# A change to a kernel

A Trainium2 kernel in raw Bass. Each change is traced through the code before it is run; then its result is given, and at the end why.

## The inputs

From the reference program:

~~~python
D_MODEL = 1024
BATCH = 1
SEQ = 512
DEPTH = 2
CHUNK = 64
EPS = 1e-6
D_FF = 2816
SSD_HEADS = 8
SSD_HEAD_DIM = 64
SSD_INNER = SSD_HEADS * SSD_HEAD_DIM
SSD_GROUPS = 2
SSD_STATE = 128
SSD_CONV = 4
SSD_XBC = SSD_INNER + 2 * SSD_GROUPS * SSD_STATE
SSD_HPG = SSD_HEADS // SSD_GROUPS
S5_WIDTH = 512
S5_GROUP = 16
S5_GROUPS = S5_WIDTH // S5_GROUP
S5_STATE = 64
ATT_HEADS = 8
ATT_HEAD_DIM = 64
ATT_WIDTH = ATT_HEADS * ATT_HEAD_DIM
LEFT_CHUNKS = 8
BAND_CHUNKS = LEFT_CHUNKS + 1
BAND = BAND_CHUNKS * CHUNK
MAX_REL = 128
POOL_WINDOWS = (2, 4, 8, 16)
POOL_GROUPS = len(POOL_WINDOWS)
POOL_WIDTH = 512
POOL_GROUP = POOL_WIDTH // POOL_GROUPS
POOL_MAX = max(POOL_WINDOWS)
EVEN_IN = SSD_INNER + SSD_XBC + SSD_HEADS + S5_WIDTH
EVEN_OUT = SSD_INNER + S5_WIDTH
ODD_IN = 3 * ATT_WIDTH + POOL_WIDTH
ODD_OUT = ATT_WIDTH + POOL_WIDTH
N_EVEN = (DEPTH + 1) // 2
N_ODD = DEPTH // 2
DEPTH_2 = 1
HEAD_DIM = 64
N_HEADS = 8
DILATED_GROUPS = ((128, 1), (512, 4), (2048, 16))
def setup_inputs(seed=0):
    out = dict(first_inputs(seed))
    for name, value in second_inputs(seed + 1).items():
        if name != "x":
            out[name + "_2"] = value
    return out
def setup_inputs(seed=0):
    import zlib
    import numpy as np
    out = dict(_drawn_inputs(seed))
    spreads = {}
    factors = {'ssd_conv_b': 2.951,
     'ssd_d': 6.791,
     's5_a_re': 64.0,
     's5_b_re': 2.771,
     's5_b_im': 2.811,
     's5_c_re': 2.834,
     's5_c_im': 2.799,
     's5_b_glu': 8.0,
     'attn_q_norm': 8.0,
     'attn_k_norm': 8.0,
     'attn_rel_bias': 8.0,
     'conv_b_2': 8.0,
     'conv_ln_g_2': 8.0,
     'conv_ln_b_2': 31.849,
     'ln1_b_2': 2.768,
     'ln2_b_2': 2.884}
    for name, (base, spread) in spreads.items():
        noise = np.random.default_rng([zlib.crc32(name.encode()), seed]).standard_normal(out[name].shape)
        drawn = base * np.exp(spread * noise) if base else spread * noise
        out[name] = jnp.asarray(drawn.astype(out[name].dtype))
    for name, factor in factors.items():
        out[name] = (out[name] * factor).astype(out[name].dtype)
    return out
~~~

## The kernel

This version passes the check below. Parts that the changes do not touch are left out, as marked.

~~~python
from contextlib import ExitStack
import numpy as np
import concourse.bass as bass
from concourse import mybir
F32 = mybir.dt.float32
F32R = mybir.dt.float32r
ALU = mybir.AluOpType
ACT = mybir.ActivationFunctionType
AX = mybir.AxisListType
P = 128
S = 512
D = 1024
DC = D // P
# ... lines 14 to 18 left out
RAW = 4
SPLIT = 2
TT = S // P
HD = 64
NEG = -1e30
# ... lines 24 to 28 left out
class Unit:
    def __init__(self, kc, src, x, k0, bank, start=True, stop=True):
        self.kc, self.src, self.x, self.k0 = kc, src, x, k0
        self.bank, self.start, self.stop = bank, start, stop
class Stage:
    def __init__(self, bodies, units, chunks, banks):
        self.bodies, self.units, self.chunks, self.banks = bodies, units, chunks, banks
        self.base = None
        self.begun = False
        self.tokens = {}
class StageSems(ExitStack):
    def __init__(self):
        super().__init__()
        self.handles = []
# ... lines 43 to 45 left out
def stage(f):
    def run(co, *args, **kwargs):
        co.begin()
        f(co, *args, **kwargs)
        co.end()
    return run
class Core:
    def __init__(self, nc, ctx, dram):
# ... lines 54 to 56 left out
        self.X = self.sb("X", [P, DC, S])
        self.Hh = self.sb("Hh", [P, DC, S], F32R)
        self.Hl = self.sb("Hl", [P, DC, S], F32R)
        self.raw = [self.sb(f"raw{j}", [P, HALF * P]) for j in range(RAW)]
        self.wh = [self.sb(f"wh{j}", [P, HALF * P], F32R) for j in range(SPLIT)]
        self.wl = [self.sb(f"wl{j}", [P, HALF * P], F32R) for j in range(SPLIT)]
        self.RS = self.sb("RS", [P, S])
        self.SS = self.sb("SS", [P, S])
        self.ones = self.sb("ones", [P, P])
        self.cols = self.sb("cols", [P, dram["cols"].shape[1]])
        self.mats = self.sb("mats", [P, 4, P])
        self.ident, self.triu, self.heads, self.swap = (self.mats[:, k, :] for k in range(4))
        self.M8 = self.sb("M8", [P, S5G])
        self.skew = self.sb("skew", [P, 40])
        self.PS = ctx.enter_context(nc.psum_tensor("PS", [P, 8, 512], F32))
        self.raw_in = [self.sem(f"raw_in{j}") for j in range(RAW)]
        self.hi_ready = self.sem("hi_ready")
        self.lo_ready = self.sem("lo_ready")
# ... lines 75 to 98 left out
        stage.base = self.stages[-1].base + RAW * self.stages[-1].bodies if self.stages else 0
# ... lines 100 to 109 left out
    def load(self, sp, st, ahead=0):
# ... lines 111 to 113 left out
        first = 2 if ahead else 1
# ... lines 115 to 120 left out
    def split_hi(self, act, st, i, j):
        kw = st.units[j].kc * P
        act.wait_ge(self.raw_in[j], 16 * (st.base // RAW + 1) + 16 * i)
        act.wait_ge(self.unit_done, st.base + j + 1 + RAW * i)
        self.nc.scalar.activation(self.wh[j % SPLIT][:, 0:kw], self.raw[j][:, 0:kw], ACT.Copy).then_inc(self.hi_ready, 1)
    def split_lo(self, dve, st, i, j):
        kw = st.units[j].kc * P
        dve.wait_ge(self.hi_ready, st.base + j + 1 + RAW * i)
        self.nc.vector.tensor_sub(self.wl[j % SPLIT][:, 0:kw], self.raw[j][:, 0:kw],
                                  self.wh[j % SPLIT][:, 0:kw].bitcast(F32)).then_inc(self.lo_ready, 1)
    def multiply(self, pe, st, bank_free, operand=None, after=0, between=None, chunk_ready=None):
        per = RAW // st.chunks
        def token_unit(i, j):
            tokens, bank, lag = st.tokens[i]
            xh, xl = st.units[j].x
            pe.wait_ge(self.lo_ready, st.base + j + 1 + RAW * i)
            for kk in range(2):
                wh, wl = (t[j % SPLIT][:, kk * S:(kk + 1) * S] for t in (self.wh, self.wl))
# ... lines 139 to 149 left out
        def turn(i, begun=0):
            for j, u in enumerate(st.units):
# ... lines 152 to 163 left out
                for k in range(u.kc):
                    if chunk_ready and j == 0:
                        pe.wait_ge(chunk_ready, k + 1)
                    wh = self.wh[j % SPLIT][:, k * P:(k + 1) * P]
                    wl = self.wl[j % SPLIT][:, k * P:(k + 1) * P]
                    first, last = u.start and k == 0, u.stop and k == u.kc - 1
# ... lines 170 to 188 left out
    def following(self, st):
        k = self.stages.index(st) + 1
        return self.stages[k] if k < len(self.stages) and self.stages[k].begun else None
    def begin_next(self, pe, st, chunk_ready, bank_read, summed):
        nxt = self.following(st)
        if nxt is not None:
            self.begin_stage(pe, nxt, chunk_ready, bank_read, summed)
    def begin_stage(self, pe, nxt, chunk_ready, bank_read, summed=None, summed_at=0):
# ... lines 197 to 200 left out
    def begin_unit(self, pe, nxt, j, chunks, bank_read=None, chunk_ready=None, first=True, last=True):
# ... lines 202 to 207 left out
        for n, k in enumerate(chunks):
            if chunk_ready:
                pe.wait_ge(chunk_ready, k + 1)
            wh = self.wh[j % SPLIT][:, k * P:(k + 1) * P]
            wl = self.wl[j % SPLIT][:, k * P:(k + 1) * P]
# ... lines 213 to 219 left out
    def wait_units(self, eng, st, i, c, part=None):
        per = RAW // st.chunks
        j = c * per + (per - 1 if part is None else part)
        eng.wait_ge(self.unit_done, SPLIT + st.base + j + 1 + RAW * i)
    def run(self, eng, st, split, read, early=None, unrolled=False, middle=None, middle_at=RAW - 1, ahead=False,
# ... lines 225 to 260 left out
        nxt = self.following(st) if follow else None
# ... lines 262 to 276 left out
def feed(co, name, x=None):
# ... lines 278 to 284 left out
def copy_stage(co, st, reads, scaled=False, loads=()):
    nc = co.nc
    name = co.tag("copy")
    bank_free = co.sem(f"{name}_bank_free")
    arrived = co.soft_sem(f"{name}_arrived") if loads else None
    scale = Scale(co) if scaled and not st.begun else None
    with nc.Block() as block:
# ... lines 292 to 306 left out
        def _(act):
            act.sem_inc(bank_free, 4)
            def read(i, c):
                if reads and reads(i, c)[0] == "act":
                    co.wait_units(act, st, i, c)
                    reads(i, c)[1](one(co.PS, c)).then_inc(bank_free, 1)
            co.run(act, st, co.split_hi, read, (lambda: scale.act(act)) if scale else None)
        @block.vector
        def _(dve):
            def read(i, c):
                if reads and reads(i, c)[0] == "dve":
                    co.wait_units(dve, st, i, c)
                    reads(i, c)[1](one(co.PS, c)).then_inc(bank_free, 1)
            co.run(dve, st, co.split_lo, read, (lambda: scale.dve(dve)) if scale else None)
def plan_ffn(co, k):
# ... lines 322 to 324 left out
        Unit(DC, lambda i, j=j: gu[bass.ds(RAW * i + j, 1)].rearrange("o p n -> p (o n)"), x, 0, j) for j in range(RAW)
    ], 2, 2))
    down = co.plan(Stage(DC // 2, [
# ... lines 328 to 331 left out
class Residual:
    def __init__(self, co, ctx, st, banks, alpha, beta, gain, SQ=None, split=True):
        name = co.tag("res")
        self.co, self.st, self.banks, self.alpha, self.beta, self.gain, self.split = co, st, banks, alpha, beta, gain, split
        self.SQ = SQ or co.sb(f"{name}_sq", [P, 2, 1, S], ctx=ctx)
        self.bank_free, self.rounded, self.squared, self.added, self.parted = (
            co.sem(f"{name}_{s}") for s in ("bank_free", "rounded", "squared", "added", "parted"))
        self.scale = Scale(co) if gain is not None and co.following(st) is not None else None
    def begin_next(self, pe):
        def bank_read(pe, bank):
            if self.banks <= bank:
                pe.wait_ge(self.bank_free, self.st.banks + DC - RAW + bank - self.banks + 1)
        def summed(pe):
            if self.scale:
                pe.wait_ge(self.added, 2 + DC)
                self.scale.pe(pe)
        self.co.begin_next(pe, self.st, self.parted, bank_read, summed)
    def dve(self, dve, i, c):
        co, v = self.co, self.co.nc.vector
        n = self.st.chunks * i + c
        co.wait_units(dve, self.st, i, c)
        x, ps = co.X[:, n, :], co.PS[:, self.banks + c, :]
        a, b = (x, ps) if self.beta == 1.0 else (ps, x)
        v.scalar_tensor_tensor(x, a, self.alpha * self.beta, b, ALU.mult, ALU.add).then_inc(self.bank_free, 1)
        if self.split:
            if n > 0:
                self.part(dve, n - 1)
            if n == DC - 1:
                self.part(dve, n)
    def part(self, dve, n):
        co, v = self.co, self.co.nc.vector
        x, hi, lo = co.X[:, n, :], co.Hh[:, n, :].bitcast(F32), co.Hl[:, n, :]
        dve.wait_ge(self.rounded, n + 1)
        if self.gain is None:
            v.tensor_sub(lo, x, hi).then_inc(self.parted, 1)
        else:
            k = self.gain + n
            v.scalar_tensor_tensor(lo, x, co.cols[:, k:k + 1], hi, ALU.mult, ALU.subtract).then_inc(self.parted, 1)
    def act(self, act, i, c):
        co = self.co
        n = self.st.chunks * i + c
        if self.split:
            act.wait_ge(self.bank_free, self.st.banks + n + 1)
            k = self.gain
            scale = 1.0 if k is None else co.cols[:, k + n:k + n + 1]
            co.nc.scalar.activation(co.Hh[:, n, :], co.X[:, n, :], ACT.Copy, scale=scale).then_inc(self.rounded, 1)
        if self.gain is not None:
            act.wait_ge(self.added, n + 1)
            co.nc.scalar.activation(self.SQ[:, c % 2], one(co.X, n), ACT.Square).then_inc(self.squared, 1)
    def pool(self, pool):
        co = self.co
        if self.gain is None:
            return
        pool.sem_inc(self.added, 1)
        co.nc.gpsimd.memset(co.SS[:], 0.0).then_inc(self.added, 1)
        st = self.st
        def turn(i):
            for c in range(st.chunks):
                n = st.chunks * i + c
                pool.wait_ge(self.squared, n + 1)
                pool.wait_ge(self.added, n + 2)
                co.nc.gpsimd.tensor_add(co.SS[:].unsqueeze(1), co.SS[:].unsqueeze(1), self.SQ[:, c % 2]).then_inc(self.added, 1)
# ... lines 394 to 413 stand in the diff
        g, X = self.co.nc.gpsimd, self.co.X
        def add(to, a, b, sem, count):
# ... lines 416 to 542 stand in the diff
        self.co = co
        self.summed, self.meaned, self.rooted, self.ready = (
            co.sem(f"{name}_{s}") for s in ("summed", "meaned", "rooted", "ready"))
    def pe(self, pe):
        co = self.co
        co.nc.tensor.matmul(co.PS[:, 7, :], co.ones[:], co.SS[:], start=True, stop=True).then_inc(self.summed, 1)
    def act(self, act):
        act.wait_ge(self.meaned, 1)
        self.co.nc.scalar.activation(self.co.RS[:], self.co.RS[:], ACT.Sqrt).then_inc(self.rooted, 1)
    def dve(self, dve):
        co = self.co
        dve.wait_ge(self.summed, 1)
        co.nc.vector.tensor_scalar(co.RS[:], co.PS[:, 7, :], 1.0 / D, EPS, ALU.mult, ALU.add).then_inc(self.meaned, 1)
        dve.wait_ge(self.rooted, 1)
        co.nc.vector.reciprocal(co.RS[:], co.RS[:]).then_inc(self.ready, 1)
        dve.wait_ge(self.ready, 1)
def rs1(co):
    return co.RS[:].unsqueeze(1)
@stage
def ffn(co, up, down, half, alpha, gain, normed=True, split=True, keep=None, cols=None, norm=None):
    nc = co.nc
    assert half == 1.0 or alpha == 1.0
    with ExitStack() as ctx:
# ... lines 566 to 568 left out
        SG = co.sb(f"{name}_sg", [P, 2, 1, S], ctx=ctx)
        T = co.sb(f"{name}_t", [P, 2, 1, S], ctx=ctx)
        UR = co.sb(f"{name}_ur", [P, 2, 1, S], ctx=ctx)
        for u in down.units:
            u.x = (Gh, Gl)
        gate_read, banks_free, gated, product, rounded, g_ready = (
            co.sem(f"{name}_{s}") for s in ("gate_read", "banks_free", "gated", "product", "rounded", "g_ready"))
        kept = co.soft_sem(f"{name}_kept") if keep is not None else None
        tables = S5Tables(co, co.sb("s5_extra", [P, 1600], ctx=ctx), cols) if cols else None
        scale = Scale(co) if normed and not up.begun else None
        if norm:
# ... lines 580 to 586 stand in the diff
        block = ctx.enter_context(nc.Block())
        @block.sync
        def _(sp):
            if tables:
                tables.load(sp)
            co.load(sp, up, RAW - 1 if scale is None and up is co.stages[0] else 0)
            co.load(sp, down)
            if norm:
                for c in range(DC):
                    sp.wait_ge(res.biased, c + 1)
                    sp.dma_start(co.dram["out"][c * P:(c + 1) * P, :], co.X[:, c, :]).then_inc(out_stored, 16)
                sp.wait_ge(out_stored, 16 * DC)
        @block.tensor
        def _(pe):
# ... lines 601 to 603 left out
            if norm:
                co.multiply(pe, down, res.bank_free, (g_ready, [HALF, FC] * 2),
                            between=lambda n: res.pe(pe, n // 2) if n % 2 else None)
                res.pe_tail(pe)
            else:
                co.multiply(pe, down, res.bank_free, (g_ready, [HALF, FC] * 2))
                res.begin_next(pe)
        @block.gpsimd
        def _(pool):
# ... lines 613 to 616 left out
            res.pool(pool)
            if keep is not None:
                for n in range(DC):
                    pool.wait_ge(res.bank_free, 2 + n + 1)
                    pool.dma_start(keep[:, n, :], co.X[:, n, :]).then_inc(kept, 16)
                pool.wait_ge(kept, 16 * DC)
        @block.scalar
        def _(act):
            def read(i, c):
                n = 2 * i + c
                if normed:
                    act.wait_ge(gate_read, n + 1)
                    nc.scalar.activation(SG[:, c], SG[:, c], ACT.Silu).then_inc(gated, 1)
                else:
                    co.wait_units(act, up, i, c, 0)
                    nc.scalar.activation(SG[:, c], one(co.PS, 2 * c), ACT.Silu).then_inc(gated, 1)
                act.wait_ge(*((product, n + 1) if normed else (banks_free, 2 + n + 1)))
                nc.scalar.activation(one(Gh, n), T[:, c], ACT.Copy).then_inc(rounded, 1)
                if tables:
# ... lines 636 to 643 stand in the diff
        @block.vector
        def _(dve):
            dve.sem_inc(banks_free, 2)
            dve.sem_inc(res.bank_free, 2)
            def read(i, c):
                n = 2 * i + c
                if normed:
                    co.wait_units(dve, up, i, c, 0)
                    nc.vector.tensor_mul(SG[:, c], one(co.PS, 2 * c), rs1(co)).then_inc(gate_read, 1)
# ... lines 653 to 655 left out
                    dve.wait_ge(banks_free, 2 + n + 1)
                    nc.vector.tensor_mul(T[:, c], UR[:, c], SG[:, c]).then_inc(product, 1)
                else:
                    co.wait_units(dve, up, i, c, 1)
                    dve.wait_ge(gated, n + 1)
                    nc.vector.tensor_mul(T[:, c], one(co.PS, 2 * c + 1), SG[:, c]).then_inc(banks_free, 1)
                dve.wait_ge(rounded, n + 1)
                nc.vector.tensor_sub(one(Gl, n), T[:, c], one(Gh, n).bitcast(F32)).then_inc(g_ready, 1)
                if tables:
# ... lines 665 to 672 stand in the diff
                    dve.wait_ge(tables.restored, 16)
                res.dve(dve, i, c)
            co.run(dve, down, co.split_lo, add, unrolled=True, middle=(lambda: res.scale.dve(dve)) if res.scale else None)
@stage
def add_stage(co, st, alpha, gain, split=True):
    nc = co.nc
    with ExitStack() as ctx:
        res = Residual(co, ctx, st, 0, alpha, 1.0, gain, split=split)
        block = ctx.enter_context(nc.Block())
# ... lines 682 to 685 left out
        def _(pe):
            co.multiply(pe, st, res.bank_free)
            res.begin_next(pe)
        @block.gpsimd
        def _(pool):
            res.pool(pool)
        @block.scalar
        def _(act):
            co.run(act, st, co.split_hi, lambda i, c: res.act(act, i, c), unrolled=True,
                   middle=(lambda: res.scale.act(act)) if res.scale else None, ahead=st.begun)
        @block.vector
        def _(dve):
            dve.sem_inc(res.bank_free, 4)
            co.run(dve, st, co.split_lo, lambda i, c: res.dve(dve, i, c), unrolled=True,
                   middle=(lambda: res.scale.dve(dve)) if res.scale else None, ahead=st.begun)
# ... lines 701 to 707 stand in the diff
            co.load(sp, st, RAW - 1)
        @block.tensor
# ... lines 710 to 728 stand in the diff
    st = co.stages[0]
    with ExitStack() as ctx:
        SQ = co.sb("enter_sq", [P, DC, S], ctx=ctx)
        loaded, rounded, squared, added, parted = (co.sem(f"enter_{s}") for s in (
            "loaded", "rounded", "squared", "added", "parted"))
        arrived = [co.sem(f"enter_arrived{c}") for c in range(DC)]
        scale = Scale(co)
        block = ctx.enter_context(nc.Block())
        @block.sync
        def _(sp):
            sp.dma_start(co.cols[:], d["cols"]).then_inc(loaded, 16)
            co.load_unit(sp, st, 0, 0)
            for c in range(DC):
                sp.dma_start(co.X[:, c, :], d["xT"][c * P:(c + 1) * P, :]).then_inc(arrived[c], 16)
# ... lines 743 to 750 left out
        def _(pool):
            nc.gpsimd.memset(co.ones[:], 1.0).then_inc(added, 1)
        @block.tensor
        def _(pe):
            pe.sem_inc(co.unit_done, SPLIT)
            def summed(pe):
                pe.wait_ge(added, DC)
                scale.pe(pe)
            co.begin_stage(pe, st, parted, lambda pe, bank: None, summed, 1)
        @block.scalar
        def _(act):
            def square(c):
                nc.scalar.activation(SQ[:, c], co.X[:, c], ACT.Square).then_inc(squared, 1)
# ... lines 764 to 778 left out
        def _(dve):
            v = nc.vector
            def add(c):
                dve.wait_ge(squared, c + 1)
                dve.wait_ge(added, c)
                v.tensor_add(co.SS[:], SQ[:, 0] if c == 1 else co.SS[:], SQ[:, c]).then_inc(added, 1)
# ... lines 785 to 802 left out
class StepSizes:
    def __init__(self, co, DT, AT, W, cols):
        self.co, self.DT, self.AT, self.W, self.cols = co, DT, AT, W, cols
        self.ready, self.exped, self.pooled, self.filled = (
            co.sem(f"dt_{s}") for s in ("ready", "exped", "pooled", "filled"))
        self.steps = 0
        self.rows = [W[:, n, :] for n in range(6)]
# ... lines 810 to 825 left out
        a.activation(self.rows[1], self.rows[1], ACT.Exp, scale=-1.0).then_inc(self.exped, 1)
# ... lines 827 to 865 left out
        co.sem(f"ein_{s}") for s in ("bank_free", "dt_bank_free", "u_taken", "z_taken", "z_active", "taken", "tapped0",
                                     "tapped", "activated", "cols_done", "cols_read", "x_done", "x_read", "cb_done",
                                     "diagonal", "cb_read", "cut_off"))
# ... lines 869 to 1035 left out
class S5Tables:
    def __init__(self, co, EX, cols):
        self.co, self.cols = co, cols
# ... lines 1039 to 1042 left out
        self.rows = [self.SP[:, k, :] for k in range(16)]
# ... lines 1044 to 1191 left out
    def wrap(self, dve, R, W, last=None):
# ... lines 1193 to 1236 left out
    def inputs(self, dve):
# ... lines 1238 to 1242 left out
        X, Y = (t.rearrange("p (g i) -> p g i", i=16) for t in (self.T1, self.T2))
# ... lines 1244 to 1282 left out
def states_and_heads(co, U, YL, GD, DRIVE, OUT, TOE, V, AT, AC, XDT, CB, XC, Z, cols):
    nc = co.nc
    d = co.dram
    with ExitStack() as ctx:
        SEG = co.sb("sh_seg", [P, 3, TRI], ctx=ctx)
        SB = co.sb("sh_s", [P, 2, 8, NB + 1], ctx=ctx)
        SQ = YL[:].rearrange("p c l b -> p c (l b)")
# ... lines 1290 to 1295 left out
        YB = lambda q: DRIVE[:, 8 * q:8 * q + 4, :].rearrange("p g n -> p (g n)")
# ... lines 1297 to 1319 left out
        def _(pe):
            mm = nc.tensor.matmul
# ... lines 1322 to 1402 left out
        def _(act):
# ... lines 1404 to 1420 left out
            def square(c):
                act.wait_ge(gated, c + 1)
                act.wait_ge(out_done, c + 1)
                nc.scalar.activation(SQ[:, c, :], XC[:, c, :], ACT.Square).then_inc(squared, 1)
            def power(h):
                act.wait_ge(seg_ready, h + 1)
                for t in range(TT - 1):
                    m = nc.scalar.activation(SEG[:, h % 3, OFF[t]:OFF[t] + S - (t + 1) * P],
                                             co.PS[:, 4 + h % 2, (t + 1) * P:], ACT.Exp,
                                             bias=AC[:, 64 + 8 * t + h:65 + 8 * t + h])
# ... lines 1431 to 1525 left out
def finish_halves(co, st, Y, YB, T, SQ, M, cols):
    nc = co.nc
    gain = cols["ssd_norm"]
    nxt = co.following(st)
# ... lines 1530 to 1534 left out
        (squared, summed, rooted, inverted, g_rounded, g_parted, normed, rounded, parted, bank_free, gates, gated) = (
            co.sem(f"fin_{s}") for s in ("squared", "summed", "rooted", "inverted", "g_rounded", "g_parted", "normed",
                                         "rounded", "parted", "bank_free", "gates", "gated"))
# ... lines 1538 to 1619 left out
            def part(c):
                src = Y[:, c, :] if c < 4 else YB[:, c - 4, :]
                dve.wait_ge(rounded, c + 1)
                v.tensor_sub(M[1][:, c, :], src, M[0][:, c, :].bitcast(F32)).then_inc(parted, 1)
# ... lines 1624 to 1643 left out
def to_buffer(co, buf, func=ACT.Copy):
# ... lines 1645 to 1651 left out
    first = feed(co, "ein_u")
# ... lines 1653 to 1655 left out
def even_mixer(co, plan, cols, gain):
# ... lines 1657 to 1659 left out
    with ExitStack() as ctx:
        U = co.sb("U", [P, 4, BL, NB], ctx=ctx)
        YL = co.sb("YL", [P, 4, BL, NB], ctx=ctx)
# ... lines 1663 to 1667 left out
        with ExitStack() as inner:
            DTV = co.sb("DTV", [P, S], ctx=inner)
            AT = co.sb("AT", [P, S], ctx=inner)
            AC = co.sb("AC", [P, 96], ctx=inner)
# ... lines 1672 to 1691 left out
    def __init__(self, co, UU, POOLED, PB, RC):
        self.co, self.UU, self.POOLED, self.PB, self.RC = co, UU, POOLED, PB, RC
        self.pooling = co.sem("pooling")
# ... lines 1695 to 1717 left out
        SQ = co.sb("oi_sq", [P, 2, S], ctx=ctx)
# ... lines 1719 to 1721 left out
        bank_free, u_ready, spread, copied, taken, squared, summed, scaled, rooted, inverted, normed, stored = (
            co.sem(f"oi_{s}") for s in ("bank_free", "u_ready", "spread", "copied", "taken", "squared", "summed", "scaled",
                                        "rooted", "inverted", "normed", "stored"))
# ... lines 1725 to 1777 left out
            def scale(k):
                dve.wait_ge(summed, k + 1)
                if k >= 2:
                    dve.wait_ge(normed, k - 1)
                of_q = k < 4
                v.tensor_scalar(R[:, k % 2, :], co.PS[:, 4 + k % 2, :], 1.0 if of_q else 1.0 / HD,
                                HD * EPS if of_q else EPS, ALU.mult, ALU.add).then_inc(scaled, 1)
# ... lines 1785 to 1817 left out
def chunk_attend(co, QK, V, BIAS, M, POOLED, PW, cols):
# ... lines 1819 to 1821 left out
    with ExitStack() as ctx:
        SC = co.sb("ca_sc", [P, 3, 2, S], ctx=ctx)
        PT = co.sb("ca_pt", [P, 2, 2, S], ctx=ctx)
        ST = co.sb("ca_st", [P, 3, 4, 2], ctx=ctx)
# ... lines 1826 to 1832 left out
        width = lambda k: (steps[k][1] + 1) * P
# ... lines 1834 to 1944 left out
def window_attend(co, QKV, MASK, PTA, PTB, OH, OL, scale, nxt):
# ... lines 1946 to 1948 left out
    with ExitStack() as ctx:
        SC = co.sb("wa_sc", [P, 3, 2, S], ctx=ctx)
        ST = co.sb("wa_st", [P, 3, 4, 2], ctx=ctx)
        scored, masked, negated, powered, inverted, normed, turned, copied, weighted, out_hi, out_lo = (
            co.sem(f"wa_{s}") for s in ("scored", "masked", "negated", "powered", "inverted", "normed", "turned", "copied",
                                        "weighted", "out_hi", "out_lo"))
# ... lines 1955 to 2079 left out
    st = feed(co, "oin")
    st.tokens = {3: (lambda t: slice(t * P, (t + 1) * P), 0, 0)}
    return st, feed(co, "oout")
def odd_mixer(co, plan, cols, gain):
# ... lines 2084 to 2086 left out
    with ExitStack() as ctx:
# ... lines 2088 to 2090 left out
        POOLED = co.sb("POOLED", [P, 4, S], ctx=ctx)
        PW = co.sb("PW", [P, 4, P], ctx=ctx)
        with ExitStack() as tmp:
            UU = co.sb("UU", [P, 4, S], ctx=tmp)
            PB = co.sb("PB", [P, 1, S], ctx=tmp)
            RC = co.sb("RC", [P, 4, 16], ctx=tmp)
# ... lines 2097 to 2104 left out
WINDOW = 2 * P + 4
# ... lines 2106 to 2109 left out
    first, step = 3 - r, WINDOW - 3 + r
    return MASK[:, first:first + 2 * step].rearrange("p (a b) -> p a b", a=2)[:, :, 0:2 * P]
class Convolution:
    def __init__(self, co, U, CV, cols):
        self.co, self.U, self.CV, self.cols = co, U, CV, cols
        self.done = 0
# ... lines 2116 to 2135 left out
        zeroed, bank_free, opened, gated, taken, cosines, sines, done, tapped = (
            co.sem(f"rope_{s}") for s in ("zeroed", "bank_free", "opened", "gated", "taken", "cosines", "sines", "done",
                                          "tapped"))
# ... lines 2139 to 2224 left out
    st = {n: feed(co, n) for n in ("hin", "hin_gate")}
# ... lines 2226 to 2234 left out
def gates_and_norm(co, st, GT, CV, CH, CL, cols):
    nc = co.nc
    gain, bias, width = cols["conv2_g"], cols["conv2_lb"], 4 * P
    with ExitStack() as ctx:
        SQ = co.sb("gn_sq", [P, 4, S], ctx=ctx)
        MR = co.sb("gn_mr", [P, 2, S], ctx=ctx)
        mean, root = MR[:, 0, :], MR[:, 1, :]
        (bank_free, summed, meaned, centered, squared, scaled, rooted, normed, biased, rounded, parted) = (
            co.sem(f"gn_{s}") for s in ("bank_free", "summed", "meaned", "centered", "squared", "scaled", "rooted",
                                        "normed", "biased", "rounded", "parted"))
# ... lines 2245 to 2250 left out
            def total(j):
                if j == RAW:
                    for c in range(4):
                        pe.wait_ge(squared, c + 1)
                        m = nc.tensor.matmul(co.PS[:, 5, :], co.ones[:], SQ[:, c, :], start=c == 0, stop=c == 3)
                    m.then_inc(summed, 1)
# ... lines 2257 to 2341 left out
            def read(i, c):
                act.wait_ge(added, 2 * i + c + 1)
                nc.scalar.activation(one(M[0], 2 * i + c), A[:, c], ACT.Copy).then_inc(rounded, 1)
# ... lines 2345 to 2348 left out
            def read(i, c):
                co.wait_units(dve, st, i, c)
                nc.vector.tensor_mul(A[:, c], one(co.PS, 2 * c), one(GT, 2 * i + c)).then_inc(first, 1)
                nc.vector.tensor_mul(B[:, c], one(co.PS, 2 * c + 1), one(GT, 8 + 2 * i + c)).then_inc(banks_free, 1)
                dve.wait_ge(banks_free, 2 + 2 * i + c + 1)
                nc.vector.tensor_add(A[:, c], A[:, c], B[:, c]).then_inc(added, 1)
                dve.wait_ge(rounded, 2 * i + c + 1)
                nc.vector.tensor_sub(one(M[1], 2 * i + c), A[:, c], one(M[0], 2 * i + c).bitcast(F32)).then_inc(done, 1)
            co.run(dve, st, co.split_lo, read)
def hybrid_mixer(co, st, cols):
    nc = co.nc
    CV = co.X[:, 0:4, :]
    with ExitStack() as ctx:
        OH = co.sb("OH", [P, 4, S], F32R, ctx)
        OL = co.sb("OL", [P, 4, S], F32R, ctx)
        with ExitStack() as inner:
            QKV = co.sb("QKV", [P, 36, S], ctx=inner)
            MASK = co.sb("MASK", [P, MW], ctx=inner)
            with ExitStack() as tmp:
                U = co.sb("conv_u", [P, 4, S + TAPS - 1], ctx=tmp)
# ... lines 2369 to 2532 left out
~~~

## The check

Each version is built for the chip and then run in the instruction-level simulator with its race detector on. The run must end, and the outputs must be finite and agree with the reference within bounds. A version can fail by a data race, a semaphore race, a deadlock, NaN or inf, wrong values, a read of memory that it has not written, or a refusal by the build. The simulator fills memory that was never written with NaN and refuses most reads of bytes that still belong to an earlier tile.

## Change 1, to the kernel above

~~~diff
--- before.py
+++ after.py
@@ -394,20 +394,24 @@
         with pool.Fori(0, st.bodies) as i:
             turn(i)
 class NormedResidual:
-    EARLY, SUM, VAR = 3, 6, 7
-    def __init__(self, co, st, banks, alpha, beta, gain, bias, rows, parts=None, early_at=EARLY):
-        self.co, self.st, self.banks, self.alpha, self.beta = co, st, banks, alpha, beta
-        self.gain, self.bias, self.parts = gain, bias, parts
-        self.early_at = early_at
-        self.KR, self.SQA, self.mean, self.root = rows[0:4]
-        self.D, self.SQ = rows[4:6], rows[6:8]
+    SUM, VAR, SHIFT, ROOT, COPY = 6, 7, 4, 5, 0
+    KNOWN = 4
+    SQUARES = {4: (0, 1, 4), 5: (2, 3, 5), 6: (6,), 7: (7,)}
+    ORDER = (0, 1, 4, 2, 3, 5, 6, 7)
+    def __init__(self, co, st, banks, alpha, beta, gain, bias, rows, parts=None, by_pool=()):
+        assert beta == 1.0
+        self.co, self.st, self.banks, self.alpha = co, st, banks, alpha
+        self.gain, self.bias, self.parts, self.by_pool = gain, bias, parts, by_pool
+        self.KR, self.SQA, self.EB, self.SQ = rows[0], rows[1], rows[4], rows[6:8]
+        self.e, self.e2, self.var, self.root, self.rs = (rows[2][:, 4 * k:4 * k + 4] for k in range(5))
+        self.minus, self.spare = rows[2][:, 20:21], rows[2][:, 21:22]
         name = co.tag("nr")
-        (self.bank_free, self.early, self.late, self.guessed, self.shifted, self.squared, self.gathered, self.summed,
-         self.meaned, self.spread, self.rooted, self.scaled, self.centered, self.normed, self.biased, self.rounded,
-         self.parted) = (
+        (self.bank_free, self.known, self.early, self.late, self.guessed, self.ahead, self.shifted, self.squared,
+         self.gathered, self.summed, self.spread, self.rooted, self.scaled, self.copied, self.centered, self.own,
+         self.normed, self.biased, self.rounded, self.parted) = (
             co.sem(f"{name}_{s}") for s in (
-                "bank_free", "early", "late", "guessed", "shifted", "squared", "gathered", "summed", "meaned", "spread",
-                "rooted", "scaled", "centered", "normed", "biased", "rounded", "parted"))
+                "bank_free", "known", "early", "late", "guessed", "ahead", "shifted", "squared", "gathered", "summed",
+                "spread", "rooted", "scaled", "copied", "centered", "own", "normed", "biased", "rounded", "parted"))
     def updated(self, eng, n):
         eng.wait_ge(self.bank_free, self.st.banks + n + 1)
     def pool(self, pool):
@@ -416,127 +420,173 @@
             if count:
                 pool.wait_ge(sem, count)
             g.tensor_add(to, a, b).then_inc(sem, 1)
-        def gather(n):
-            pool.wait_ge(self.squared, n + 1)
-            if n == 1:
+        def gather(k):
+            pool.wait_ge(self.squared, k + 1)
+            if k == 1:
                 add(self.SQA, self.SQ[0], self.SQ[1], self.gathered, 0)
-            elif n > 1:
-                add(self.SQA, self.SQA, self.SQ[n % 2], self.gathered, n - 1)
+            else:
+                add(self.SQA, self.SQA, self.SQ[k % 2], self.gathered, k - 1)
         SSA, SSB = self.co.SS[:], self.co.RS[:]
+        g.memset(self.minus, -float(self.KNOWN)).then_inc(self.known, 1)
         self.updated(pool, 1)
         add(SSA, X[:, 0, :], X[:, 1, :], self.early, 0)
         self.updated(pool, 2)
         add(SSA, SSA, X[:, 2, :], self.early, 1)
+        self.updated(pool, 3)
+        pool.wait_ge(self.early, 2)
+        add(SSB, SSA, X[:, 3, :], self.late, 0)
+        gather(1)
         self.updated(pool, 4)
-        add(SSB, X[:, 3, :], X[:, 4, :], self.late, 0)
-        gather(1)
+        add(SSB, SSB, X[:, 4, :], self.late, 1)
+        for k in (2, 3, 4):
+            gather(k)
         self.updated(pool, 5)
-        add(SSB, SSB, X[:, 5, :], self.late, 1)
-        gather(2)
-        gather(3)
+        add(SSB, SSB, X[:, 5, :], self.late, 2)
+        gather(5)
         self.updated(pool, 6)
-        add(SSB, SSB, X[:, 6, :], self.late, 2)
-        for n in (4, 5, 6):
-            gather(n)
-        pool.wait_ge(self.meaned, 1)
-        for c in range(DC):
-            g.tensor_sub(X[:, c, :], X[:, c, :], self.mean).then_inc(self.centered, 1)
+        add(SSB, SSB, X[:, 6, :], self.late, 3)
+        gather(6)
+        if self.by_pool:
+            pool.wait_ge(self.copied, 1)
+        for c in self.by_pool:
+            g.tensor_sub(X[:, c, :], X[:, c, :], self.EB).then_inc(self.centered, 1)
     def pe(self, pe, n):
-        if n == self.early_at:
+        if n == 3:
             pe.wait_ge(self.early, 2)
             self.co.nc.tensor.matmul(self.co.PS[:, self.SUM, :], self.co.ones[:], self.co.SS[:], start=True,
                                      stop=True).then_inc(self.summed, 1)
     def pe_tail(self, pe):
-        mm, PS, ones = self.co.nc.tensor.matmul, self.co.PS, self.co.ones[:]
+        PS, X = self.co.PS, self.co.X
+        def total(bank, src, col, first=False, last=False):
+            for t in range(TT):
+                m = self.co.nc.tensor.matmul(PS[:, bank, t:t + 1], src[:, t * P:(t + 1) * P], col,
+                                             start=first and t == 0, stop=last and t == TT - 1)
+            return m
+        def over_rows(bank, col):
+            for t in range(TT):
+                m = self.co.nc.tensor.matmul(PS[:, bank, t * P:(t + 1) * P], col[:, t:t + 1].broadcast_to([P, P]),
+                                             self.co.ident, start=True, stop=True)
+            m.then_inc(self.summed, 1)
+        one_col = self.co.ones[:, 0:1]
+        pe.wait_ge(self.known, 1)
         pe.wait_ge(self.guessed, 1)
-        mm(PS[:, self.SUM, :], ones, self.co.SS[:], start=True, stop=False)
-        pe.wait_ge(self.late, 3)
-        mm(PS[:, self.SUM, :], ones, self.co.RS[:], start=False, stop=False)
+        total(self.SUM, self.KR, self.minus, first=True)
+        pe.wait_ge(self.late, 4)
+        total(self.SUM, self.co.RS[:], one_col)
         self.updated(pe, DC - 1)
-        mm(PS[:, self.SUM, :], ones, self.co.X[:, DC - 1, :], start=False, stop=True).then_inc(self.summed, 1)
+        total(self.SUM, X[:, DC - 1, :], one_col, last=True).then_inc(self.summed, 1)
         pe.wait_ge(self.gathered, DC - 2)
-        mm(PS[:, self.VAR, :], ones, self.SQA, start=True, stop=False)
+        total(self.VAR, self.SQA, one_col, first=True)
         pe.wait_ge(self.squared, DC)
-        mm(PS[:, self.VAR, :], ones, self.SQ[(DC - 1) % 2], start=False, stop=True).then_inc(self.summed, 1)
-        if self.parts:
-            self.co.begin_next(pe, self.st, self.parted, self.bank_read, lambda pe: None)
+        total(self.VAR, self.SQ[(DC - 1) % 2], one_col, last=True).then_inc(self.summed, 1)
+        pe.wait_ge(self.spread, 1)
+        over_rows(self.SHIFT, self.e)
+        if self.by_pool:
+            over_rows(self.COPY, self.e)
+        pe.wait_ge(self.scaled, 1)
+        over_rows(self.ROOT, self.rs)
+    def begin_pair(self, pe, nxt):
+        co = self.co
+        for k in range(DC):
+            for j in range(2):
+                co.begin_unit(pe, nxt, j, (k,), self.bank_read, self.parted if j == 0 else None, first=k == 0,
+                              last=k == DC - 1)
+        co.begin_unit(pe, nxt, 2, range(DC), self.bank_read)
     def bank_read(self, pe, bank):
         if self.banks <= bank:
             pe.wait_ge(self.bank_free, self.st.banks + DC - RAW + bank - self.banks + 1)
-    def chunks(self, n):
-        return {4: (0, 1), 5: (2, 3), 6: (4, 5, 6), 7: (7,)}.get(n, ())
-    def dve(self, dve, i, c):
+    def dve(self, dve, n):
         co, v = self.co, self.co.nc.vector
-        n = self.st.chunks * i + c
-        co.wait_units(dve, self.st, i, c)
-        x, ps = co.X[:, n, :], co.PS[:, self.banks + c, :]
-        a, b = (x, ps) if self.beta == 1.0 else (ps, x)
-        v.scalar_tensor_tensor(x, a, self.alpha * self.beta, b, ALU.mult, ALU.add).then_inc(self.bank_free, 1)
-        if n == self.EARLY + 1:
-            dve.wait_ge(self.summed, 1)
-            v.tensor_scalar(self.KR, co.PS[:, self.SUM, :], 1.0 / (self.EARLY * P), None, ALU.mult).then_inc(self.guessed, 1)
-            dve.wait_ge(self.guessed, 1)
-        for m in self.chunks(n):
-            self.updated(dve, m)
-            if m >= 2:
-                dve.wait_ge(self.squared, m - 1)
-            v.tensor_sub(self.D[m % 2], co.X[:, m, :], self.KR).then_inc(self.shifted, 1)
-    def act(self, act, i, c):
-        n = self.st.chunks * i + c
-        for m in self.chunks(n):
-            act.wait_ge(self.shifted, m + 1)
-            if m >= 2:
-                act.wait_ge(self.gathered, max(m - 2, 1))
-            self.co.nc.scalar.activation(self.SQ[m % 2], self.D[m % 2], ACT.Square).then_inc(self.squared, 1)
-    def dve_tail(self, dve):
-        co, v = self.co, self.co.nc.vector
-        e, width = self.D[0], float(D)
-        def part(c):
-            dve.wait_ge(self.rounded, c + 1)
-            k = self.bias + c
-            v.scalar_tensor_tensor(self.parts[1][:, c, :], co.X[:, c, :], co.cols[:, k:k + 1],
-                                   self.parts[0][:, c, :].bitcast(F32), ALU.add, ALU.subtract).then_inc(self.parted, 1)
+        co.wait_units(dve, self.st, n // self.st.chunks, n % self.st.chunks)
+        x, ps = co.X[:, n, :], co.PS[:, self.banks + n % self.st.chunks, :]
+        if n < self.KNOWN:
+            v.scalar_tensor_tensor(x, x, self.alpha, ps, ALU.mult, ALU.add).then_inc(self.bank_free, 1)
+        else:
+            dve.wait_ge(self.ahead, n - self.KNOWN + 1)
+            v.tensor_add(x, x, ps).then_inc(self.bank_free, 1)
+    def guess(self, dve):
+        dve.wait_ge(self.summed, 1)
+        self.co.nc.vector.tensor_scalar(self.KR, self.co.PS[:, self.SUM, :], 1.0 / (3 * P), None,
+                                        ALU.mult).then_inc(self.guessed, 1)
+        dve.wait_ge(self.guessed, 1)
+    def shift(self, dve, *chunks):
+        for n in chunks:
+            x = self.co.X[:, n, :]
+            if n < self.KNOWN:
+                self.updated(dve, n)
+                if n == 3:
+                    dve.wait_ge(self.late, 1)
+                self.co.nc.vector.tensor_sub(x, x, self.KR).then_inc(self.shifted, 1)
+            else:
+                self.co.nc.vector.scalar_tensor_tensor(x, x, self.alpha, self.KR, ALU.mult,
+                                                       ALU.subtract).then_inc(self.ahead, 1)
+    def read(self, dve, n):
+        self.dve(dve, n)
+        if n == 3:
+            self.guess(dve)
+        self.shift(dve, *{3: (4, 0, 1), 4: (5, 2, 3), 5: (6, 7)}.get(n, ()))
+    def act(self, act, n):
+        for m in self.SQUARES.get(n, ()):
+            k = self.ORDER.index(m)
+            if m < self.KNOWN:
+                act.wait_ge(self.shifted, m + 1)
+            else:
+                self.updated(act, m)
+            if k >= 2:
+                act.wait_ge(self.gathered, max(k - 2, 1))
+            self.co.nc.scalar.activation(self.SQ[k % 2], self.co.X[:, m, :], ACT.Square).then_inc(self.squared, 1)
+    def dve_stats(self, dve):
+        PS, v, width = self.co.PS, self.co.nc.vector, float(D)
         dve.wait_ge(self.summed, 2)
-        v.tensor_scalar(self.mean, co.PS[:, self.SUM, :], 1.0 / width, None, ALU.mult).then_inc(self.meaned, 1)
-        dve.wait_ge(self.meaned, 1)
-        dve.wait_ge(self.squared, DC - 1)
-        v.tensor_sub(e, self.mean, self.KR).then_inc(self.spread, 1)
+        v.tensor_scalar(self.e, PS[:, self.SUM, 0:TT], 1.0 / width, None, ALU.mult).then_inc(self.spread, 1)
         dve.wait_ge(self.spread, 1)
-        v.tensor_mul(e, e, e).then_inc(self.spread, 1)
+        v.tensor_mul(self.e2, self.e, self.e).then_inc(self.spread, 1)
         dve.wait_ge(self.spread, 2)
         dve.wait_ge(self.summed, 3)
-        v.scalar_tensor_tensor(self.root, co.PS[:, self.VAR, :], 1.0 / width, e, ALU.mult, ALU.subtract).then_inc(self.spread, 1)
+        v.scalar_tensor_tensor(self.var, PS[:, self.VAR, 0:TT], 1.0 / width, self.e2, ALU.mult,
+                               ALU.subtract).then_inc(self.spread, 1)
         dve.wait_ge(self.rooted, 1)
-        v.reciprocal(self.root, self.root).then_inc(self.scaled, 1)
-        dve.wait_ge(self.scaled, 1)
-        for c in range(DC):
-            dve.wait_ge(self.centered, c + 1)
-            k = self.gain + c
-            v.scalar_tensor_tensor(co.X[:, c, :], co.X[:, c, :], co.cols[:, k:k + 1], self.root, ALU.mult,
-                                   ALU.mult).then_inc(self.normed, 1)
-            if self.parts and c:
-                part(c - 1)
-        if self.parts:
-            part(DC - 1)
-    def act_tail(self, act):
+        v.reciprocal(self.rs, self.root).then_inc(self.scaled, 1)
+    def center(self, dve, c):
+        x = self.co.X[:, c, :]
+        if c == 0:
+            dve.wait_ge(self.summed, 4)
+        self.co.nc.vector.tensor_sub(x, x, self.co.PS[:, self.SHIFT, :]).then_inc(self.own, 1)
+        dve.wait_ge(self.own, c + 1)
+    def scale(self, dve, c):
+        x = self.co.X[:, c, :]
+        if c == 0:
+            dve.wait_ge(self.summed, 6 if self.by_pool else 5)
+        if c in self.by_pool:
+            dve.wait_ge(self.centered, self.by_pool.index(c) + 1)
+        self.co.nc.vector.tensor_mul(x, x, self.co.PS[:, self.ROOT, :]).then_inc(self.normed, 1)
+    def part(self, eng, engine, c):
+        eng.wait_ge(self.biased, c + 1)
+        if c:
+            eng.wait_ge(self.parted, c)
+        engine.tensor_sub(self.parts[1][:, c, :], self.co.X[:, c, :],
+                          self.parts[0][:, c, :].bitcast(F32)).then_inc(self.parted, 1)
+    def act_table(self, act):
+        k = self.co.eps
+        self.co.nc.scalar.activation(self.spare, self.co.cols[:, k:k + 1], ACT.Sqrt)
+    def act_root(self, act):
         co, a = self.co, self.co.nc.scalar
         k = co.eps
         act.wait_ge(self.spread, 3)
-        a.activation(self.root, self.root, ACT.Sqrt, bias=co.cols[:, k:k + 1]).then_inc(self.rooted, 1)
-        if self.parts:
-            for c in range(DC):
-                k = self.bias + c
-                act.wait_ge(self.normed, c + 1)
-                a.activation(self.parts[0][:, c, :], co.X[:, c, :], ACT.Identity,
-                             bias=co.cols[:, k:k + 1]).then_inc(self.rounded, 1)
-        else:
-            self.add_bias(act, self.normed)
-    def add_bias(self, act, ready):
+        a.activation(self.root, self.var, ACT.Sqrt, bias=co.cols[:, k:k + 1]).then_inc(self.rooted, 1)
+        if self.by_pool:
+            act.wait_ge(self.summed, 5)
+            a.activation(self.EB, co.PS[:, self.COPY, :], ACT.Copy).then_inc(self.copied, 1)
+    def act_affine(self, act):
+        co, a = self.co, self.co.nc.scalar
         for c in range(DC):
-            k = self.bias + c
-            act.wait_ge(ready, c + 1)
-            self.co.nc.scalar.activation(self.co.X[:, c, :], self.co.X[:, c, :], ACT.Identity,
-                                         bias=self.co.cols[:, k:k + 1]).then_inc(self.biased, 1)
+            g, b = (co.cols[:, k + c:k + c + 1] for k in (self.gain, self.bias))
+            x = co.X[:, c, :]
+            act.wait_ge(self.normed, c + 1)
+            if self.parts:
+                a.activation(self.parts[0][:, c, :], x, ACT.Identity, bias=b, scale=g).then_inc(self.rounded, 1)
+                act.wait_ge(self.rounded, c + 1)
+            a.activation(x, x, ACT.Identity, bias=b, scale=g).then_inc(self.biased, 1)
 class Scale:
     def __init__(self, co):
         name = co.tag("scale")
@@ -580,7 +630,7 @@
             MR = co.sb(f"{name}_mr", [P, 2, S], ctx=ctx)
             res = NormedResidual(co, down, 4, alpha, half, *norm, [
                 UR[:, 0, 0, :], UR[:, 1, 0, :], MR[:, 0, :], MR[:, 1, :], T[:, 0, 0, :], T[:, 1, 0, :], SG[:, 0, 0, :],
-                SG[:, 1, 0, :]])
+                SG[:, 1, 0, :]], by_pool=(3, 4, 5, 6, 7))
             out_stored = co.sem(f"{name}_out_stored")
         else:
             res = Residual(co, ctx, down, 4, alpha, half, gain, SQ=SG, split=split)
@@ -636,8 +686,13 @@
                     tables.act(act, n)
             co.run(act, up, co.split_hi, read, (lambda: scale.act(act)) if scale else None, unrolled=tables is not None)
             if norm:
-                co.run(act, down, co.split_hi, lambda i, c: res.act(act, i, c), unrolled=True)
-                res.act_tail(act)
+                def square(i, c):
+                    if 2 * i + c == DC - 1:
+                        res.act_table(act)
+                    res.act(act, 2 * i + c)
+                co.run(act, down, co.split_hi, square, unrolled=True)
+                res.act_root(act)
+                res.act_affine(act)
                 return
             co.run(act, down, co.split_hi, lambda i, c: res.act(act, i, c), unrolled=True,
                    middle=(lambda: res.scale.act(act)) if res.scale else None)
@@ -665,8 +720,12 @@
                     tables.dve(dve, n)
             co.run(dve, up, co.split_lo, read, (lambda: scale.dve(dve)) if scale else None, unrolled=tables is not None)
             if norm:
-                co.run(dve, down, co.split_lo, lambda i, c: res.dve(dve, i, c), unrolled=True)
-                res.dve_tail(dve)
+                co.run(dve, down, co.split_lo, lambda i, c: res.read(dve, 2 * i + c), unrolled=True)
+                res.dve_stats(dve)
+                for c in range(DC):
+                    if c not in res.by_pool:
+                        res.center(dve, c)
+                    res.scale(dve, c)
                 return
             def add(i, c):
                 if tables and i == 0 and c == 0:
@@ -701,7 +760,8 @@
 @stage
 def add_and_norm(co, st, alpha, gain, bias, rows):
     nc = co.nc
-    res = NormedResidual(co, st, 0, alpha, 1.0, gain, bias, rows, (co.Hh, co.Hl), early_at=4)
+    nxt = co.following(st)
+    res = NormedResidual(co, st, 0, alpha, 1.0, gain, bias, rows, (co.Hh, co.Hl))
     with nc.Block() as block:
         @block.sync
         def _(sp):
@@ -710,19 +770,59 @@
         def _(pe):
             co.multiply(pe, st, res.bank_free, between=lambda n: res.pe(pe, n))
             res.pe_tail(pe)
+            res.begin_pair(pe, nxt)
         @block.gpsimd
         def _(pool):
             res.pool(pool)
+            pool.wait_ge(co.lo_ready, nxt.base + 1)
+            pool.wait_ge(co.hi_ready, nxt.base + 2)
+            nc.gpsimd.tensor_sub(co.wl[1][:, 0:DC * P], co.raw[1][:, 0:DC * P],
+                                 co.wh[1][:, 0:DC * P].bitcast(F32)).then_inc(co.lo_ready, 1)
+            for c in range(1, DC - 1):
+                res.part(pool, nc.gpsimd, c)
         @block.scalar
         def _(act):
-            co.run(act, st, co.split_hi, lambda i, c: res.act(act, i, c), unrolled=True, middle=lambda: res.act_tail(act),
-                   middle_at=SPLIT, ahead=st.begun)
-            res.add_bias(act, res.parted)
+            for j in range(RAW):
+                co.split_hi(act, st, 1, j)
+                if j >= 2:
+                    res.act(act, j + 2)
+            co.split_hi(act, nxt, 0, 0)
+            res.act(act, 6)
+            res.act_table(act)
+            res.act(act, 7)
+            co.split_hi(act, nxt, 0, 1)
+            res.act_root(act)
+            res.act_affine(act)
+            co.split_hi(act, nxt, 0, 2)
+            co.split_hi(act, nxt, 0, 3)
         @block.vector
         def _(dve):
             dve.sem_inc(res.bank_free, 4)
-            co.run(dve, st, co.split_lo, lambda i, c: res.dve(dve, i, c), unrolled=True, middle=lambda: res.dve_tail(dve),
-                   middle_at=SPLIT, ahead=st.begun)
+            for n in range(3):
+                res.read(dve, n)
+            co.split_lo(dve, st, 1, 0)
+            res.dve(dve, 3)
+            res.guess(dve)
+            co.split_lo(dve, st, 1, 1)
+            res.shift(dve, 4, 0, 1)
+            res.dve(dve, 4)
+            co.split_lo(dve, st, 1, 2)
+            res.shift(dve, 5, 2, 3)
+            res.dve(dve, 5)
+            co.split_lo(dve, st, 1, 3)
+            res.shift(dve, 6, 7)
+            res.dve(dve, 6)
+            co.split_lo(dve, nxt, 0, 0)
+            res.dve(dve, 7)
+            res.dve_stats(dve)
+            for c in range(DC):
+                res.center(dve, c)
+                res.scale(dve, c)
+                if c == 1:
+                    res.part(dve, nc.vector, 0)
+            res.part(dve, nc.vector, DC - 1)
+            co.split_lo(dve, nxt, 0, 2)
+            co.split_lo(dve, nxt, 0, 3)
 @stage
 def enter(co, gain):
     nc, d = co.nc, co.dram
~~~

### Trace

1. Hunks in order.
- `NormedResidual.__init__`: new banks SHIFT 4, ROOT 5, COPY 0. `rows[2]` is cut into `e`, `e2`, `var`, `root`, `rs` (columns 0–19), `minus` (20) and `spare` (21). `EB` is `rows[4]`. New semaphores are `known`, `ahead`, `copied`, `own`.
- `pool`: memset of `minus`, new sum chain, centring only for `by_pool`.
- `pe`/`pe_tail`: `total` leaves 4 columns per bank; `over_rows` spreads them over 512 columns. `begin_pair` is new.
- DVE and ACT methods: X is shifted in place and squared directly; new scale, affine and part.
- `ffn`: `by_pool=(3,4,5,6,7)`, new tails.
- `add_and_norm`: hand-written engine orders; Pool makes `wl[1]` of the next stage.

2. Arithmetic. `SSA` is raw X0+X1+X2. `KR` is its total over 3·128. Chunks 4–7 become `alpha*x - KR` and then gain `ps`; chunks 0–3 get `tensor_sub(x, x, self.KR)`. `SSB` is raw X0..X3 plus shifted X4, X5, X6, and X7 is added by PE. `minus` is -4, and KR summed over 128 partitions gives -512·KR, which matches four raw chunks. So `e` is mean minus KR, the squares are of shifted values, and var = E[s²] - e² holds. Centring by `e` leaves x - mean.

3. Does a shift overwrite an X that Pool still sums? X0–X2: `guess` waits `summed` 1, and PE issues that matmul after `early` 2. X3: `dve.wait_ge(self.late, 1)`. X4–X6 are next overwritten by centring, after `summed` 4; PE passed `late` 4 before that. X7 is read by PE before `summed` 2. Every overwrite is ordered.

4. Squares. The order is (0,1,4,2,3,5,6,7). ACT writes `SQ[k % 2]` after `gathered >= max(k-2,1)`. k=2 needs gather(1), value 1; k=4 needs gather(2), value 2; k=7 needs gather(5), value 5. Pool gathers 1 to 6, so PE's `gathered` 6 covers SQA, and `squared` 8 covers SQ[1]. `shifted` runs 1..4 for chunks 0..3; other chunks use `updated`. The counts agree.

5. PSUM flags. `total` sets start only for t=0, clearing the whole bank. The Trainium skill's PSUM page says a later write overwrites where the bit is clear and adds where it is set, so columns 1–3 start fresh and then accumulate. In `over_rows` four starts share a bank, but each column slice is written once, and data is not cleared. out[m,n] = sum over k of e[k,t]·ident[k,n] = e[n,t], which is the token layout `total` made.

6. Banks. In ffn the residual reads banks 4 and 5. SHIFT follows `spread` 1, which follows `summed` 2, which follows `updated(pe, 7)`; both banks are read by then. ROOT is later still. COPY takes bank 0 of the finished up stage. In `add_and_norm`, banks 0–3 are the stage's and the next stage's: `bank_read` asks `bank_free >= 9 + bank`, that is chunk 4+bank read. DVE then reads banks 4 and 5 while PE writes 0–2. No bank is shared.

7. `summed` values: 1 early, 2 SUM, 3 VAR, 4 SHIFT, then 5 COPY and 6 ROOT in ffn, 5 ROOT otherwise. `scale` waits `6 if self.by_pool else 5`. ACT's copy waits 5. All are PE increments, which the TensorE page says complete in program order.

8. Can the earlier guess deadlock in `add_and_norm`? DVE reads 0–2, splits unit 4, reads 3, then waits `summed` 1. PE's n=3 call needs `early` 2, only X0–X2. Where `between` is called is left out; the old pairing there was call 4 with read 4, now call 3 with read 3. In ffn the call is n=7, the second unit of chunk 3, again what read(3) awaits. Nothing PE needs first sits behind DVE's wait.

9. ACT there: `split_hi(1,2)`, then squares 0,1,4, needing `updated` 4 and `gathered` 1. DVE does `dve(4)` after shifts 0,1; Pool's gather(1) follows late 1. Then `split_hi(1,3)` and squares 2,3,5: shift 3 needs `late` 1, already issued before gather(1); k=5 needs `gathered` 3, reached before Pool waits `updated` 5. `split_hi(nxt,0,0)` needs unit 6 done, whose low half DVE made before `dve(5)`. DVE's `split_lo(nxt,0,0)` waits only for that. The chain ends.

10. `lo_ready` now has two incrementers. Pool waits `nxt.base + 1`, so unit 0 comes first. DVE's unit 2 waits `hi_ready` base+3; ACT made that after `unit_done` base+3, i.e. unit 0 done (the initial SPLIT is 2). In `begin_pair` unit 0's k=7 follows unit 1's k=0, which needs Pool's increment. Whether `begin_unit` waits `lo_ready` is in lines left out; with the wait the order is fixed. `wl[1]` is free when Pool writes: `hi_ready` base+2 followed `unit_done` base+2, all of the old stage.

11. `parted` has two incrementers too. `if c: eng.wait_ge(self.parted, c)` serialises DVE's 0, Pool's 1–6, DVE's 7. Unit 0's last chunk waits `parted` 8, before DVE's split of unit 2, so no cycle forms. Hh is read only after `biased`, which follows `rounded`; ACT overwrites X after `act.wait_ge(self.rounded, c + 1)`.

12. Same-engine hazards. DVE waits `ahead`, `guessed`, `own` and `spread` before dependents. Pool's `add(SSB, SSA, ...)` is preceded by `early` 2. In ffn `own` counts 1–3 for chunks 0–2, and `centered` index+1 covers 3–7. `EB` is T's first half, last read in the up stage.

13. Operands. Pool touches only SBUF: centring uses `EB`, not bank 0. Each DVE op has one PSUM tensor. The [P,1] `minus` is memset before `known`; `spare` is never read. Whether the builder takes the zero-step stationary operand, whether `rows[2]` is free at the stage's start, and the value behind `assert beta == 1.0` rest on lines left out.

14. No fault is met in the printed lines. The riskiest new access is Pool's write of `wl[1]` beside DVE's splits; `pool.wait_ge(co.hi_ready, nxt.base + 2)` closes it for memory, and the interleaved `begin_pair` for the count. The forecast is a pass, with residual doubt about the left-out lines.

Verdict before the run: it passes the check (chance of passing: 77 in 100).

### Result

The version passed the check. It also gave the right result on a Trainium2 chip.

## Why change 1 passed

A near version failed with a data race:

~~~text
PsumBankConflict: PSUM bank conflict (core 0): Activation READ(PS) and the earlier DVE READ(PS) both use PSUM bank 4, partitions 0-31, and nothing orders them: the earlier instruction is DVE instruction #1845 and engine Activation is only synchronized with DVE instructions through #1843.
Prior Instruction I-15706 : DVE TensorTensor wait:S[nr_300_summed_310]>=4 out=[dt.float32@X_set:[[4096, 128], [1, 512]]] in=[dt.float32@X_set:[[4096, 128], [1, 512]], dt.float32@PS_set+2048:[[4096, 128], [1, 512]]] op=AluOpType.subtract  update:S[nr_300_own_316]++1
[cut]
~~~

From that version to this one:

~~~diff
--- before.py
+++ after.py
@@ -395,5 +395,5 @@
             turn(i)
 class NormedResidual:
-    SUM, VAR, SHIFT, ROOT = 6, 7, 4, 5
+    SUM, VAR, SHIFT, ROOT, COPY = 6, 7, 4, 5, 0
     KNOWN = 4
     SQUARES = {4: (0, 1, 4), 5: (2, 3, 5), 6: (6,), 7: (7,)}
@@ -482,4 +482,6 @@
         pe.wait_ge(self.spread, 1)
         over_rows(self.SHIFT, self.e)
+        if self.by_pool:
+            over_rows(self.COPY, self.e)
         pe.wait_ge(self.scaled, 1)
         over_rows(self.ROOT, self.rs)
@@ -555,5 +557,5 @@
         x = self.co.X[:, c, :]
         if c == 0:
-            dve.wait_ge(self.summed, 5)
+            dve.wait_ge(self.summed, 6 if self.by_pool else 5)
         if c in self.by_pool:
             dve.wait_ge(self.centered, self.by_pool.index(c) + 1)
@@ -574,6 +576,6 @@
         a.activation(self.root, self.var, ACT.Sqrt, bias=co.cols[:, k:k + 1]).then_inc(self.rooted, 1)
         if self.by_pool:
-            act.wait_ge(self.summed, 4)
-            a.activation(self.EB, co.PS[:, self.SHIFT, :], ACT.Copy).then_inc(self.copied, 1)
+            act.wait_ge(self.summed, 5)
+            a.activation(self.EB, co.PS[:, self.COPY, :], ACT.Copy).then_inc(self.copied, 1)
     def act_affine(self, act):
         co, a = self.co, self.co.nc.scalar
~~~

The easiest place to break is the mean shift in `ffn`. PE broadcasts `e` over rows, then two engines use it at once: DVE through `center` (chunks 0–2) and ACT, which copies it into `self.EB` for Pool, since GpSimd has no PSUM access. Nothing orders those reads.

In the near version both waited `summed` 4 and both read `PS[:, self.SHIFT, :]`. The message names the DVE side: a subtract on `PS_set+2048`, four banks of 512 on, so bank 4, incrementing `nr_300_own_316`. That is `center`, on chunk 0 by its X offset. ACT was synchronised only through DVE #1843, while the subtract was #1845. Its cut text does not print ACT's instruction; the `ACT.Copy` reading bank 4 is the likely one.

The rule is in the message and the Trainium skill's PSUM page: two engines on one bank and quadrant collide, reads against reads included. Here `over_rows(self.COPY, self.e)` writes a second copy to bank 0, and ACT reads `co.PS[:, self.COPY, :]` after `summed` 5. DVE keeps banks 4 and 5. The extra increment moves ROOT to `summed` 6, which `6 if self.by_pool else 5` follows. `add_and_norm` has an empty `by_pool`, so ACT makes no copy there.

The trace in hindsight. Steps 1, 6 and 7 hold the deciding facts: "COPY takes bank 0", SHIFT in bank 4, ACT waiting 5 and `scale` 6. They never set ACT's copy against DVE's `center` as concurrent reads, and step 14 named Pool's `wl[1]` write as riskiest instead, so the real risk was closed only in passing.

Step 13 is false in "Each DVE op has one PSUM tensor": `tensor_mul(self.e2, self.e, self.e)` has none; the true bound is at most one. The other counts recount correctly.

Steps 8, 10 and 13 leaned on left-out lines: where `between` is called, whether `begin_unit` waits `lo_ready`, and the zero-step stationary operand, `rows[2]` and `beta`. The pass shows that none of these makes a fault in this build, and the right chip result agrees.

To carry over. When a value left in PSUM gains a second reader on another engine, check that the two reads are ordered or in different banks or quadrants, and that every later wait on the producer's semaphore counts any broadcast added for it.
